# A change to a kernel

A Trainium2 kernel in raw Bass. Each change is traced through the code before it is run; then its result is given, and at the end why.

## The inputs

From the reference program:

~~~python
D_MODEL = 1024
BATCH = 1
SEQ = 512
DEPTH = 1
MIX_WIDTH = D_MODEL
A_HEADS = 4
A_WIDTH = MIX_WIDTH // 2
A_HEAD_DIM = A_WIDTH // A_HEADS
CHUNK = 128
B_WIDTH = MIX_WIDTH - A_WIDTH
CONV_WIDTH = 3
IN_WIDTH = 2 * A_WIDTH + 3 * B_WIDTH
MEM_LEN = 256
X_HEADS = 4
X_HEAD_DIM = D_MODEL // X_HEADS
PEER_HEADS = 8
N_KEYS = 128
N_EXPERTS = N_KEYS * N_KEYS
PEER_TOPK = 16
D_KEY = 256
HALF_KEY = D_KEY // 2
PEER_BLOCK = 128
LN_EPS = 1e-5
DN_ALPHA = (2 * DEPTH) ** 0.25
DN_BETA = (8 * DEPTH) ** -0.25
kernel_name = "hybrid_sgu_shortconv_xattn_peer_deepnorm"
_drawn_inputs = setup_inputs
def setup_inputs(seed: int = 0) -> dict:
    key = jax.random.key(seed)
    ks = jax.random.split(key, 24)
    L, D = DEPTH, D_MODEL
    return {
        "x": _normal(ks[0], (BATCH, SEQ, D), 1.0),
        "mem": _normal(ks[1], (BATCH, MEM_LEN, D), 1.0),
        "w_in": _normal(ks[2], (L, D, IN_WIDTH), D ** -0.5),
        "b_in": _normal(ks[3], (L, IN_WIDTH), 0.02),
        "sgu_g": 1.0 + _normal(ks[4], (L, A_HEADS, A_HEAD_DIM), 0.02),
        "sgu_b": _normal(ks[5], (L, A_HEADS, A_HEAD_DIM), 0.02),
        "w_spatial": _normal(ks[6], (L, A_HEADS, CHUNK, CHUNK), CHUNK ** -0.5),
        "b_spatial": 1.0 + _normal(ks[7], (L, A_HEADS, CHUNK), 0.02),
        "conv_w": _normal(ks[8], (L, CONV_WIDTH, 1, B_WIDTH), CONV_WIDTH ** -0.5),
        "w_mix_out": _normal(ks[9], (L, MIX_WIDTH, D), MIX_WIDTH ** -0.5 * DN_BETA),
        "ln1_g": 1.0 + _normal(ks[10], (L, D), 0.02),
        "ln1_b": _normal(ks[11], (L, D), 0.02),
        "w_xq": _normal(ks[12], (L, D, D), D ** -0.5),
        "w_xkv": jnp.concatenate([_normal(ks[13], (L, D, D), D ** -0.5),
                                  _normal(ks[14], (L, D, D), D ** -0.5 * DN_BETA)], axis=-1),
        "w_xo": _normal(ks[15], (L, D, D), D ** -0.5 * DN_BETA),
        "ln2_g": 1.0 + _normal(ks[16], (L, D), 0.02),
        "ln2_b": _normal(ks[17], (L, D), 0.02),
        "w_pq": _normal(ks[18], (L, D, PEER_HEADS * D_KEY), D ** -0.5),
        "sub_keys": _normal(ks[19], (L, PEER_HEADS, 2, N_KEYS, HALF_KEY), HALF_KEY ** -0.5),
        "w_down": _normal(ks[20], (L, N_EXPERTS, D), D ** -0.5),
        "w_up": _normal(ks[21], (L, N_EXPERTS, D), DN_BETA),
        "ln3_g": 1.0 + _normal(ks[22], (L, D), 0.02),
        "ln3_b": _normal(ks[23], (L, D), 0.02),
    }
def setup_inputs(seed=0):
    import zlib
    import numpy as np
    out = dict(_drawn_inputs(seed))
    spreads = {}
    factors = {'sgu_g': 3.437, 'sgu_b': 3.823, 'b_spatial': 3.081, 'ln3_g': 2.823, 'ln3_b': 2.91}
    for name, (base, spread) in spreads.items():
        noise = np.random.default_rng([zlib.crc32(name.encode()), seed]).standard_normal(out[name].shape)
        drawn = base * np.exp(spread * noise) if base else spread * noise
        out[name] = __import__('jax').numpy.asarray(drawn.astype(out[name].dtype))
    for name, factor in factors.items():
        out[name] = (out[name] * factor).astype(out[name].dtype)
    return out
~~~

## The kernel

This version passes the check below. Parts that the changes do not touch are left out, as marked.

~~~python
import concourse.bass as bass
from concourse import mybir
from contextlib import ExitStack
from itertools import accumulate
F32 = mybir.dt.float32
F32R = mybir.dt.float32r
BF16 = mybir.dt.bfloat16
F16 = mybir.dt.float16
U32 = mybir.dt.uint32
ALU = mybir.AluOpType
ACT = mybir.ActivationFunctionType
AX = mybir.AxisListType
P = 128
D = 1024
S = 512
M = 256
KC = D // P
# ... lines 18 to 23 left out
NK = 128
# ... lines 25 to 37 left out
        self.sem, self.n = sem, 0
# ... lines 39 to 45 left out
class Ring:
# ... lines 47 to 56 left out
    def low_first(self, pool, s):
        pool.wait_ge(self.hi_done, s + 1)
        self.nc.gpsimd.tensor_tensor(self.w_lo[:, s, :], self.raw[:, s, :], self.w_hi[:, s, :].bitcast(F32),
                                     ALU.subtract).then_inc(self.split_done, 1)
def front_parts(nc, sems, t, units, ring, next_ring):
    b_hi, b_lo, ps, ident = t["b_hi"], t["b_lo"], t["ps"], t["ident"]
    ctx = ExitStack()
    with ctx:
        def sb(name, shape, dt=F32):
            return ctx.enter_context(nc.sbuf_tensor(name, shape, dt))
        def sem(name):
            return sems.enter_context(nc.semaphore(name))
        raw, w_hi, w_lo, raw_full, hi_done, split_done = (
            ring.raw, ring.w_hi, ring.w_lo, ring.raw_full, ring.hi_done, ring.split_done)
        with ExitStack() as shared:
            xt_raw, kt, tok = (shared.enter_context(nc.sbuf_tensor(name, shape, F32)) for name, shape in (
# ... lines 73 to 103 left out
        h_t, c_t = xt_raw[:, 4, :], xt_raw[:, 5, :]
# ... lines 105 to 182 left out
        def front_pool(pool):
            def split_low(r, s):
                u = RING * r + s
                held(pool, hi_done, u + 1, passed_pool)
                nc.gpsimd.tensor_tensor(w_lo[:, s, :], raw[:, s, :], w_hi[:, s, :].bitcast(F32),
                                        ALU.subtract).then_inc(split_done, 1)
# ... lines 189 to 198 left out
            for u in range(U_XQ + RING, FRONT_UNITS):
# ... lines 200 to 203 left out
                nc.gpsimd.tensor_tensor(lo, raw[:, u % RING, :], hi.bitcast(F32), ALU.subtract).then_inc(split_done, 1)
# ... lines 205 to 207 left out
        def front_act(act):
            highs = iter(range(FRONT_UNITS))
            def high_parts(until):
                for u in highs:
# ... lines 212 to 221 left out
                    nc.scalar.activation(parts(u)[0], raw[:, s, :], ACT.Copy).then_inc(hi_done, 1)
# ... lines 223 to 225 left out
            nc.scalar.activation(w_hi[:, 0, 0:HALF], raw[:, 0, 0:HALF], ACT.Copy).then_inc(half_hi, 1)
            act.wait_ge(mem_full[0], 16)
            nc.scalar.activation(mem_t_hi[:, 0:2, :], kt[:, 0:2, :], ACT.Copy).then_inc(mem_hi, 1)
            act.wait_ge(raw_full[0], 16)
            nc.scalar.activation(w_hi[:, 0, HALF:], raw[:, 0, HALF:], ACT.Copy).then_inc(hi_done, 1)
            next(highs)
            for i in range(1, KC // 2):
                c = slice(2 * i, 2 * i + 2)
                act.wait_ge(mem_full[i], 16)
                nc.scalar.activation(mem_t_hi[:, c, :], kt[:, c, :], ACT.Copy).then_inc(mem_hi, 1)
            def x_high(i):
                c = slice(i * KC // 2, (i + 1) * KC // 2)
                act.wait_ge(x_full[i], 16)
                nc.scalar.activation(a_hi[:, c, :], xt_raw[:, c, :], ACT.Copy).then_inc(x_hi, 1)
# ... lines 240 to 257 left out
            for b in range(TB):
                act.wait_ge(va_in, b + 1)
                nc.scalar.activation(tok[:, b, :], tok[:, b, :], ACT.Gelu).then_inc(va_gelu, 1)
            act.wait_ge(var_ready, 1)
            nc.scalar.activation(sd[:], vc[:], ACT.Sqrt).then_inc(sd_ready, 1)
            for j in range(4):
                high_parts(U_CONV + 3 * (j + 1) + RING)
                act.wait_ge(z_read, 3 * j + 3)
                nc.scalar.activation(b_hi[:, 4 + j, :], y_t[:, j % 2, :], ACT.Copy).then_inc(yhi_done, 1)
# ... lines 267 to 273 left out
            for j in range(4):
                act.wait_ge(y_made, j + 1)
                nc.scalar.activation(b_hi[:, j, :], y_t[:, j % 2, :], ACT.Copy).then_inc(yhi_done, 1)
# ... lines 277 to 279 left out
            def x1_high(b):
                act.wait_ge(x1_tr, b + 1)
                nc.scalar.activation(a_hi[:, :, b * P:(b + 1) * P],
                                     ps[:, 2 * b:2 * b + 2, :].rearrange("p a (c j) -> p (a c) j", j=P),
                                     ACT.Copy).then_inc(x1_hi, 1)
            def query_out(n):
                e = n if n < KC else XQ_AGAIN[n - KC]
                act.wait_ge(xq_done, n + 1)
                nc.scalar.activation(q_t[:, e, tokens(n // KC)], ps[:, n % 4, 0:S // 2], ACT.Copy).then_inc(q_ready, 1)
            def exponents(b):
# ... lines 290 to 292 left out
                for h in range(XH):
                    nc.scalar.activation(probs[:, b % 2, h, :],
                                         ps[:, pair_bank(b) + h // 2, (h % 2) * M:(h % 2 + 1) * M], ACT.Exp,
                                         bias=nmx[:, b, h:h + 1], scale=XD ** -0.5,
                                         accum_out=sm[:, b, h:h + 1]).then_inc(exp_done, 1)
            def probs_high(b):
                act.wait_ge(p_tr, b + 1)
                nc.scalar.activation(b_hi[:, :, b * P:(b + 1) * P],
                                     ps[:, pair_bank(b):pair_bank(b) + 2, :].rearrange("p a (c j) -> p (a c) j", j=P),
                                     ACT.Copy).then_inc(p_hi, 1)
# ... lines 303 to 310 left out
            def x2_high(b):
                act.wait_ge(x2_tr, b + 1)
                nc.scalar.activation(b_hi[:, :, b * P:(b + 1) * P],
                                     ps[:, pair_bank(b):pair_bank(b) + 2, :].rearrange("p a (c j) -> p (a c) j", j=P),
                                     ACT.Copy).then_inc(x2_hi, 1)
# ... lines 316 to 323 left out
            for m in range(MB):
                nc.scalar.activation(v_hi[:, m, :], ps[:, 4 + 2 * m:6 + 2 * m, :], ACT.Copy).then_inc(vhi_done, 1)
# ... lines 326 to 366 left out
        def front_pe(pe):
# ... lines 368 to 371 left out
            def by_token(u0, n, banks, x_hi_, x_lo_, order, first=0, part_ready=None, blockwise=False, between=None,
                         start_order=None, banks_free=None):
                def part(i, b):
# ... lines 375 to 384 left out
                whole = n - 3 if blockwise else n
# ... lines 386 to 394 left out
                if blockwise:
# ... lines 396 to 404 left out
                    part(i3, b0).then_inc(block_done, 1)
                    part(i1, b3).then_inc(unit_done, 1)
                    part(i2, b2)
                    part(i3, b1).then_inc(block_done, 1)
                    part(i2, b3).then_inc(unit_done, 1)
                    part(i3, b2).then_inc(block_done, 1)
                    part(i3, b3).then_inc(unit_done, 1)
# ... lines 412 to 581 left out
        def front_dve(dve):
            step, added = Count(dve_step), Count(res_added)
            def done():
                dve.wait_ge(dve_step, step.n)
# ... lines 586 to 610 left out
            def variance_wide():
                done()
                nc.vector.tensor_scalar(vc[:], mv[:, :, 1], EPS, None, ALU.add).then_inc(var_ready, 1)
# ... lines 614 to 643 left out
            def normal(b, bank, in_bank, ready):
# ... lines 645 to 648 left out
                nc.vector.scalar_tensor_tensor(out=wide(xres[:, b, :]), in0=x, scalar=rc[:, b:b + 1],
                                               in1=wide(lnb[:]), op0=ALU.mult, op1=ALU.add).then_inc(ready, 1)
            def low_part(lo_, hi_, src, sem_):
                nc.vector.tensor_tensor(lo_, src, hi_.bitcast(F32), ALU.subtract).then_inc(sem_, 1)
# ... lines 653 to 687 left out
            for b in range(TB):
                nc.vector.tensor_tensor(tok[:, b, :], ps[:, b, :], bias_va[:], ALU.add).then_inc(va_in, 1)
# ... lines 690 to 707 left out
            nc.vector.tensor_tensor(tok[:], tok[:], sgu_b[:].unsqueeze(1).broadcast_to([P, TB, HALF]),
                                    ALU.add).then_inc(va_ready, 1)
# ... lines 710 to 714 left out
            for j in range(4):
# ... lines 716 to 718 left out
                nc.vector.tensor_scalar(h_t, ps[:, (4 + 3 * j) % KC, :], bcol[:, 8 + j:9 + j], None,
                                        ALU.add).then_inc(z_read, 1)
                dve.wait_ge(z_read, 3 * j + 1)
                dve.wait_ge(unit_done, U_CONV + 3 * j + 2)
                nc.vector.scalar_tensor_tensor(out=zc[:, 2:], in0=ps[:, (5 + 3 * j) % KC, :],
                                               scalar=bcol[:, 16 + j:17 + j], in1=h_t,
                                               op0=ALU.add, op1=ALU.mult).then_inc(z_read, 1)
# ... lines 726 to 736 left out
                nc.vector.scalar_tensor_tensor(out=y_t[:, j % 2, :], in0=ps[:, (6 + 3 * j) % KC, :],
                                               scalar=bcol[:, 12 + j:13 + j], in1=c_t,
                                               op0=ALU.add, op1=ALU.mult).then_inc(z_read, 1)
# ... lines 740 to 744 left out
            for h in range(AH):
                nc.vector.tensor_tensor(tok[:, h, :].rearrange("p (b j) -> p b j", b=TB),
                                        ps[:, h, :].rearrange("p (b j) -> p b j", b=TB),
                                        bsp[:, h, :].unsqueeze(1).broadcast_to([P, TB, P]), ALU.add).then_inc(mix_read, 1)
            for h in range(AH):
# ... lines 750 to 752 left out
                nc.vector.tensor_tensor(y_t[:, h % 2, :], u_t[:, h, :], tok[:, h, :], ALU.mult).then_inc(y_made, 1)
# ... lines 754 to 850 left out
def first_queries(nc, t, ring, s, pair):
    b_hi, b_lo = t["b_hi"], t["b_lo"]
# ... lines 853 to 876 left out
def top_experts(nc, step, done, k, b, between, gates_read, bank_free, found):
# ... lines 878 to 907 left out
    nc.vector.tensor_tensor(k["ex"][:], top[:], top[:, :, 0:1].broadcast_to([P, PH, TOPK]),
                            ALU.subtract).then_inc(k["exp_in"], 1)
# ... lines 910 to 923 left out
    step(nc.vector.scalar_tensor_tensor(out=i, in0=j, scalar=-6.0, in1=i, op0=ALU.add, op1=ALU.max))
    done()
    step(nc.vector.scalar_tensor_tensor(out=i, in0=ff, scalar=-48.0, in1=i, op0=ALU.add, op1=ALU.max))
# ... lines 927 to 930 left out
    step(nc.vector.scalar_tensor_tensor(out=jp, in0=i, scalar=24.0, in1=j, op0=ALU.add, op1=ALU.add))
    step(nc.vector.scalar_tensor_tensor(out=fb, in0=i, scalar=16.0, in1=fb, op0=ALU.mult, op1=ALU.min))
# ... lines 933 to 959 left out
    step(nc.vector.scalar_tensor_tensor(out=out, in0=k["ex"][:], scalar=scale,
                                        in1=k["gsum"][:].unsqueeze(2).broadcast_to([P, PH, TOPK]),
                                        op0=ALU.mult, op1=ALU.mult))
def score_parts(nc, ctx, t, units, ring, next_ring, room):
    b_hi, b_lo, ps = t["b_hi"], t["b_lo"], t["ps"]
    def sem(name):
        return ctx.enter_context(nc.semaphore(name))
# ... lines 967 to 997 left out
    def scores_pool(pool):
        def split_low(r, s):
            u = RING * r + s
            held(pool, hi_done, u + 1, passed_pool)
            nc.gpsimd.tensor_tensor(w_lo[:, s, :], raw[:, s, :], w_hi[:, s, :].bitcast(F32),
                                    ALU.subtract).then_inc(split_done, 1)
# ... lines 1004 to 1009 left out
    def scores_pe(pe):
# ... lines 1011 to 1045 left out
        for s in range(RING):
# ... lines 1047 to 1049 left out
            else:
                pe.wait_ge(t["gelu_done"], s - DOWN_BANKS + 1)
            down_tile(nc, t, next_ring, s).then_inc(t["down_done"], 1)
    def scores_act(act):
        def high_part(r, s):
# ... lines 1055 to 1057 left out
            nc.scalar.activation(w_hi[:, s, :], raw[:, s, :], ACT.Copy).then_inc(hi_done, 1)
        def queries_out(r, s, first):
# ... lines 1060 to 1063 left out
            nc.scalar.activation(qs[:, s, :], ps[:, 4 + s if first else s, :], ACT.Copy).then_inc(qs_ready, 1)
# ... lines 1065 to 1078 left out
        def done():
            dve.wait_ge(dve_step, steps.n)
# ... lines 1081 to 1097 left out
DB = TB - 1
DT = DB * P
GB = TB - 1
HK = PH * TOPK
TILES = NK
RT = 8
RJ = 2
HT = RT // 2
GSCALE = 2.0 ** 15
W4 = RING
ACTS = 4
ROWS = 4
LEAD = 11
BLOCK_TILES = 32
CHOICE_TILES = 16
EXP_TILE = 6
# ... lines 1114 to 1119 stand in the diff
GG = 4
KEPT = DB - 1
PB = NK // PIECES
XB = 6
XT = 16
T = DT - XT
XQ = P // XT
XM = HK // XQ
# ... lines 1128 to 1136 stand in the diff
DOWN_BANKS = 2
GATE_BANK = 3
PICK_BANK = 5
def down_tile(nc, t, ring, s):
    out, b_hi, b_lo = t["ps"][:, s % DOWN_BANKS, 0:T], t["b_hi"], t["b_lo"]
    for c in range(KC):
        w = slice(c * P, (c + 1) * P)
        nc.tensor.matmul(out, ring.w_hi[:, s, w], b_hi[:, c, 0:T], start=c == 0, stop=False)
        nc.tensor.matmul(out, ring.w_hi[:, s, w], b_lo[:, c, 0:T], start=False, stop=False)
        last = nc.tensor.matmul(out, ring.w_lo[:, s, w], b_hi[:, c, 0:T], start=False, stop=c == KC - 1)
    return last
CHOICE_DOTS = 10
BLOCK_DOTS = tuple(range(1, 17)) + (16,) + tuple(i for i in range(17, 32) for _ in range(1 + (i % 2 == 0 or i == 31)))
X_FIRST = 2 * len(BLOCK_DOTS) + 22
def dot_steps():
    steps = []
    for b in range(DB):
        steps += [LEAD + BLOCK_TILES * b + i for i in BLOCK_DOTS]
    first = LEAD + BLOCK_TILES * DB
    left = NR - len(steps)
    return steps + [first + i * (TILES - first) // left for i in range(left)]
def extra_row(r):
    return r - X_FIRST if X_FIRST <= r < X_FIRST + XM else None
def gathered_row(r):
    return r if r < X_FIRST else r - XM
def program(nc, t, all_units, out, rings):
    b_hi, b_lo, ps, ident = t["b_hi"], t["b_lo"], t["ps"], t["ident"]
# ... lines 1164 to 1166 left out
    with ctx:
        front_sp, front_pool, front_act, front_pe, front_dve = front_parts(nc, ctx, t, all_units, front_ring, query_ring)
        def sb(name, shape, dt=F32):
            return ctx.enter_context(nc.sbuf_tensor(name, shape, dt))
        def sem(name):
            return ctx.enter_context(nc.semaphore(name))
        raw, w_hi, w_lo, raw_full, hi_done, split_done = (
            ring.raw, ring.w_hi, ring.w_lo, ring.raw_full, ring.hi_done, ring.split_done)
        act_t = sb("act_t", [P, ACTS, DT])
# ... lines 1176 to 1183 left out
        fi = ps[:, GATE_BANK, 0:2 * HK].bitcast(U32).rearrange("p (s h i) -> p s h i", s=2, h=PH)
        k = {"v16": t["v16"], "i16": t["i16"], "c0": c0[:], "c1": c1, "top": sb("top", [P, PH, TOPK]),
             "flat": sb("flat", [P, PH, TOPK], U32), "fi": fi,
# ... lines 1187 to 1191 left out
        k["place"] = ps[:, PICK_BANK, 0:2 * HK].rearrange("p (s h i) -> p s h i", s=2, h=PH)
        k["keys"] = ps[:, PICK_BANK, 2 * HK:4 * HK].rearrange("p (h s i) -> p h s i", s=2, h=PH)
        cols = ps[:, PICK_BANK, 0:2 * P].bitcast(F16).rearrange("p (i j) -> p i j", i=4)
        rows = sb("rows", [P, ROWS, D])
# ... lines 1196 to 1204 stand in the diff
        total, spread, centre, eps = (sb(name, [P, TB]) for name in ("total", "spread", "centre", "eps"))
        rc, nt = sb("rc3", [P, TB]), sb("nt3", [P, TB])
        xb_in = b_hi[:, :, DT:].bitcast(F32)
        xb = ps[:, XB:XB + 2, :]
        acc = ps[:, XB:XB + 2, :]
        h_t = c0[:].rearrange("p h c -> p (h c)")[:, 0:HS * DT].rearrange("p (s j) -> p s j", s=HS)
        gate_u = [x[:].rearrange("p b s i -> p (b s i)").rearrange("p (b u j) -> p b u j", b=KEPT, u=GG)
                  for x in (t["v16"], t["i16"])]
        flat_g = gmat[:].rearrange("p b j -> p (b j)")
        xres = flat_g[:, 0:TB * D].rearrange("p (b d) -> p b d", b=TB)
        lng, lnb = flat_g[:, TB * D:TB * D + D], flat_g[:, TB * D + D:TB * D + 2 * D]
# ... lines 1216 to 1221 stand in the diff
        gelu_done = t["gelu_done"]
        act_stored = [sem(f"act_stored{i}") for i in range(ACTS)]
        exp_in, exp_out = sem("exp_in"), sem("exp_out")
        k["exp_in"] = exp_in
        const_full, xb_ready = sem("const_full"), sem("xb_ready")
        experts_ready, row_free = sem("experts_ready"), sem("row3_free")
        row_full = [sem(f"row3_full{i}") for i in range(ROWS)]
        ident_ready, picks_ready, picks_turned = sem("ident_ready"), sem("picks_ready"), sem("picks_turned")
        eq_step, gb_step, gb_ready, half_done, half_free = (
            sem("eq_step"), sem("gb_step"), sem("gb_ready"), sem("half_done"), sem("half_free"))
        gate_stored = sem("gate_stored")
        act_full = [sem(f"act_full{i}") for i in range(HS)]
        gate_full = [sem(f"gate_full{i}") for i in range(2)]
        h_ready, h_hi_done, h_split = sem("h_ready"), sem("h_hi_done"), sem("h_split")
        coef_done, x2_full, ln_full = sem("coef_done"), sem("x2_full"), sem("ln3_full")
# ... lines 1237 to 1242 stand in the diff
        var_ready, sd_ready, res_ready, out_done = sem("var4_ready"), sem("sd4_ready"), sem("res_ready"), sem("out_done")
        dve_step = sem("dve3_step")
        sc_ready, scores_sp, scores_pool, scores_pe, scores_act, scores_dve = score_parts(
            nc, ctx, t, units, query_ring, ring, flat_g[:, 0:8192])
        block = ctx.enter_context(nc.Block())
        dots = dot_steps()
        tail = LEAD + BLOCK_TILES * DB
# ... lines 1250 to 1256 stand in the diff
        def _(sp):
            front_sp(sp)
            scores_sp(sp)
            def load(u):
                sp.wait_ge(split_done, u - W4 + 1)
                src = t["down_t"][u] if u < TILES else t["up_t"][u - TILES]
                sp.dma_start(raw[:, u % W4, :], src).then_inc(raw_full[u % W4], 16)
            def load_act(j):
                if j >= HS:
                    sp.wait_ge(h_split, j - HS + 1)
                sp.wait_ge(act_stored[j % ACTS], 16 * (j // ACTS) + 16)
                sp.dma_start(h_t[:, j % HS, :], t["act_d"][j]).then_inc(act_full[j % HS], 16)
# ... lines 1269 to 1276 left out
            for u in range(TILES):
                sp.wait_ge(gelu_done, u + 1)
                if u == LEAD:
                    for i in range(XQ):
                        sp.dma_start(x_rows[i * XT:(i + 1) * XT], t["x2_d"][KEPT, XS:, :].rearrange(
                            "p (c j) -> p c j", c=KC)).then_inc(x_rows_full, 16)
                if u == ASK_TILE:
                    sp.wait_ge(x_picked, 1)
                    sp.dma_start(t["x_ids_d"], k["flat"][XS:].rearrange("p h k -> p (h k)")).then_inc(x_ids_stored, 16)
# ... lines 1286 to 1299 stand in the diff
                    sp.wait_ge(gate_stored, 16 * PIECES * KEPT)
                    load_gates(0)
                    load_gates(1)
                    for j in range(HS):
                        load_act(j)
            for j in range(HS, 2 * W4):
                load_act(j)
# ... lines 1307 to 1313 stand in the diff
                    sp.wait_ge(h_ready, 2 * late_tiles)
                    sp.dma_start(xres[:, 0:DB, :], t["x2_d"][0:DB].rearrange("b p d -> p b d")).then_inc(x2_full, 16)
                    sp.dma_start(lng, t["ln3_g"].partition_broadcast(P)).then_inc(ln_full, 16)
                    sp.dma_start(lnb, t["ln3_b"].partition_broadcast(P)).then_inc(ln_full, 16)
# ... lines 1318 to 1326 left out
        def _(pool):
            front_pool(pool)
            scores_pool(pool)
            def split_low(u):
                s = u % W4
                pool.wait_ge(hi_done, u + 1)
                nc.gpsimd.tensor_tensor(w_lo[:, s, :], raw[:, s, :], w_hi[:, s, :].bitcast(F32),
                                        ALU.subtract).then_inc(split_done, 1)
            def gather(r):
                j = r % ROWS
                if r >= ROWS:
                    pool.wait_ge(row_free, r - ROWS + 1)
# ... lines 1339 to 1341 left out
                m = r - NR if r >= NR else gathered_row(r)
                ids = expert[:, m:m + 1] if x is None else x_expert[:, x:x + 1]
                nc.gpsimd.indirect_dma_start(rows[:, j, :], None, t["w_down"] if r < NR else t["w_up"],
                                             bass.IndirectOffsetOnAxis(ap=ids, axis=0)).then_inc(row_full[j], 16)
            nc.gpsimd.memset(act_t[:, :, T:], GSCALE).then_inc(act_const, 1)
            for u in range(TILES):
# ... lines 1348 to 1354 left out
            for j in range(TILES):
                if j == 0:
                    for m in range(ROWS - 1):
                        gather(NR + m)
                if j + ROWS - 1 < HK:
                    gather(NR + ROWS - 1 + j)
        @block.scalar
        def _(act):
            front_act(act)
            scores_act(act)
            def high_part(u):
                act.wait_ge(raw_full[u % W4], 16 * (u // W4) + 16)
                act.wait_ge(tile_done, u - W4 + 1)
                nc.scalar.activation(w_hi[:, u % W4, :], raw[:, u % W4, :], ACT.Copy).then_inc(hi_done, 1)
            def gelu(u):
                act.wait_ge(tile_done, u + 1)
                if u >= ACTS:
                    act.wait_ge(act_stored[u % ACTS], 16 * (u // ACTS))
                nc.scalar.activation(act_t[:, u % ACTS, 0:T], ps[:, u % DOWN_BANKS, 0:T], ACT.Gelu).then_inc(gelu_done, 1)
# ... lines 1374 to 1376 left out
            def gate_out(b, rho):
                for i in range(2):
                    act.wait_ge(half_done, halves * b + 2 * rho + i + 1)
                    c = slice(RT * rho + HT * i, RT * rho + HT * i + HT)
                    nc.scalar.activation(gmat[:, :, c].rearrange("p b j -> p j b"),
                                         ps[:, GATE_BANK + i, :].rearrange("p (j b) -> p j b", j=HT),
                                         ACT.Copy).then_inc(half_free, 1)
            def store_piece(b, i):
                if i == 0:
                    act.wait_ge(half_free, halves * (b + 1))
                act.dma_start(t["gate_d"][b, :, PB * i * P:(PB * i + PB) * P],
                              gmat[:, PB * i:PB * i + PB, :].rearrange("p b j -> p (b j)")).then_inc(gate_stored, 16)
            def h_high(j):
# ... lines 1390 to 1397 stand in the diff
                b, i = divmod(u - LEAD, BLOCK_TILES)
                if u == W4 - 1:
                    act.wait_ge(xb_full, 16)
                    act.wait_ge(sc_ready, NS)
                    nc.scalar.activation(ident_h[:], ident[:], ACT.Copy).then_inc(ident_ready, 1)
                    nc.scalar.activation(xb.rearrange("p i (c j) -> p (i c) j", j=P), xb_in, ACT.Copy
                                         ).then_inc(xb_ready, 1)
                if u == EXP_TILE + 1:
                    exponent(1)
                if u >= LEAD and b < DB and i == EXP_TILE:
                    exponent(b + 2)
                if u >= LEAD and b < DB and i >= CHOICE_TILES and ROUNDS * b + i - CHOICE_TILES < last_round:
# ... lines 1410 to 1418 stand in the diff
                    for piece in STORES[i]:
                        store_piece(b - 1, piece)
                if u == PRODUCT_TILE + 2:
                    h_high(0)
                    h_high(1)
            act.wait_ge(row_free, NR)
            nc.scalar.activation(coef, dn[:], ACT.Gelu).then_inc(coef_done, 1)
            nc.scalar.activation(sd[:], gate[:, 0, 0:TB], ACT.Sqrt)
            h_high(2)
            for j in range(TILES):
                if j + 3 < TILES:
                    h_high(j + 3)
                if j + W4 < TILES:
                    high_part(TILES + j + W4)
# ... lines 1433 to 1435 left out
            def moments(i, x):
                junk = rows[:, i, :].rearrange("p (i c) -> p i c", i=2)
                nc.scalar.activation(junk, x, ACT.Copy, accum_out=total[:, i:i + 1]).then_inc(act_step, 1)
                act.wait_ge(act_step, 3 * i - 2)
                nc.scalar.activation(centre[:, i:i + 1], total[:, i:i + 1], ACT.Copy, scale=-1.0 / D
                                     ).then_inc(act_step, 1)
                act.wait_ge(act_step, 3 * i - 1)
                nc.scalar.activation(junk, x, ACT.Square, bias=centre[:, i:i + 1], accum_out=spread[:, i:i + 1]
# ... lines 1444 to 1447 left out
            act.wait_ge(row_free, NR + HK)
            for b in range(DB):
# ... lines 1450 to 1452 left out
        def _(pe):
            front_pe(pe)
            scores_pe(pe)
            def turn_picks(b):
# ... lines 1457 to 1462 left out
                last.then_inc(picks_turned, 1)
# ... lines 1464 to 1495 left out
            for u in range(W4, TILES):
# ... lines 1497 to 1500 left out
                pe.wait_ge(gelu_done, u - DOWN_BANKS + 1)
                down_tile(nc, t, ring, u % W4).then_inc(tile_done, 1)
# ... lines 1503 to 1507 left out
            pe.wait_ge(half_free, halves * DB)
            def up_part(j, b):
                s = (TILES + j) % W4
                hh, hl = h_slot(b_hi, j % W4), h_slot(b_lo, j % W4)
                for h in range(2):
# ... lines 1513 to 1516 left out
                    last = nc.tensor.matmul(o, hl[:, b, :], w_hi[:, s, c], start=False, stop=j == TILES - 1)
                return last
            for j in range(TILES - BY_BLOCK):
                pe.wait_ge(split_done, TILES + j + 1)
                pe.wait_ge(h_split, j + 1)
                for b in range(DB) if j else (1, 2, 0):
                    if j == 0 and b == 0:
                        pe.wait_ge(gelu_done, TILES)
                    last = up_part(j, b)
                last.then_inc(tile_done, 1)
            for b in range(DB):
                for j in range(TILES - BY_BLOCK, TILES):
                    if b == 0:
                        pe.wait_ge(split_done, TILES + j + 1)
                        pe.wait_ge(h_split, j + 1)
# ... lines 1532 to 1534 left out
        def _(dve):
            front_dve(dve)
            scores_dve(dve)
            step_count = Count(dve_step)
            step = step_count.up
            def done():
                dve.wait_ge(dve_step, step_count.n)
            def dot(r):
# ... lines 1543 to 1571 stand in the diff
                step(nc.vector.tensor_tensor(part[:, 2], left, part[:, 1], ALU.subtract))
                done()
            def extra_ready(e):
                rho = last_round + e
                dve.wait_ge(half_done, 2 * rho)
                tok = slice(RT * e, RT * e + RT)
# ... lines 1578 to 1582 left out
                step(nc.vector.tensor_tensor(x_eq_b, many, over(cols[:, 1, at]), ALU.is_equal))
                step(nc.vector.tensor_tensor(x_eq_a[:, rho % 2], many, over(cols[:, 0, at]), ALU.is_equal))
                done()
                for part in range(3):
                    step(nc.vector.tensor_tensor(x_gb[:, part], x_eq_b, over(x_part[:, part, tok]), ALU.mult))
                done()
                dve.sem_inc(gb_ready, 1)
            def dots_until(m):
                while made[0] < m:
                    dot(made[0])
# ... lines 1593 to 1601 stand in the diff
                nc.vector.scalar_tensor_tensor(out=of[:, KEPT, :], in0=of[:, KEPT, :], scalar=1.0 / GSCALE,
# ... lines 1603 to 1610 stand in the diff
                nc.vector.tensor_tensor(w_lo[:, s, :], raw[:, s, :], w_hi[:, s, :].bitcast(F32),
                                        ALU.subtract).then_inc(split_done, 1)
            def row(j):
                r = NR + j
                dve.wait_ge(row_full[r % ROWS], 16 * (r // ROWS) + 16)
                dve.wait_ge(row_free, r)
                nc.vector.scalar_tensor_tensor(out=acc, in0=rows[:, r % ROWS, :].rearrange("p (i c) -> p i c", i=2),
                                               scalar=coef[:, j:j + 1], in1=acc, op0=ALU.mult, op1=ALU.add
                                               ).then_inc(row_free, 1)
            def split_low(u):
                s = u % W4
                dve.wait_ge(hi_done, u + 1)
                nc.vector.tensor_tensor(w_lo[:, s, :], raw[:, s, :], w_hi[:, s, :].bitcast(F32),
                                        ALU.subtract).then_inc(split_done, 1)
# ... lines 1625 to 1627 left out
            step(nc.vector.scalar_tensor_tensor(out=ef, in0=k["ab"][:, 0].rearrange("p h k -> p (h k)"),
                                                scalar=float(NK), in1=k["ab"][:, 1].rearrange("p h k -> p (h k)"),
                                                op0=ALU.mult, op1=ALU.add))
# ... lines 1631 to 1637 left out
            for b in range(DB):
# ... lines 1639 to 1647 left out
                nc.vector.tensor_tensor(picks[:, 3], gparts[:, 0], picks[:, 2], ALU.subtract).then_inc(picks_ready, 1)
# ... lines 1649 to 1654 left out
                dve.wait_ge(picks_turned, b + 1)
                for i in range(ROUNDS - XROUNDS if b == KEPT else ROUNDS):
# ... lines 1657 to 1660 left out
                    tok = slice(RT * i, RT * i + RT)
                    of = [cols[:, j, tok].rearrange("p (g j) -> p g j", j=RJ).unsqueeze(2).broadcast_to(
                        [P, RT // RJ, P, RJ]) for j in range(4)]
                    many = numbers[:].unsqueeze(1).broadcast_to([P, RT // RJ, P, RJ])
                    nc.vector.tensor_tensor(eq_b[:], many, of[1], ALU.is_equal).then_inc(eq_step, 1)
                    nc.vector.tensor_tensor(eq_a[:, q], many, of[0], ALU.is_equal).then_inc(eq_step, 1)
                    dve.wait_ge(eq_step, 2 * rho + 1)
                    nc.vector.tensor_tensor(gb[:, q, 0], eq_b[:], of[2], ALU.mult).then_inc(gb_step, 1)
                    nc.vector.tensor_tensor(gb[:, q, 1], eq_b[:], of[3], ALU.mult).then_inc(gb_step, 1)
# ... lines 1670 to 1674 left out
            for u in range(tail, TILES):
# ... lines 1676 to 1681 left out
                if u == PRODUCT_TILE:
                    dve.wait_ge(half_free, halves * DB)
                    for j in range(3):
                        product(j)
                if u == SPLIT_TILE:
                    dve.wait_ge(split_done, SPLIT_TILE + W4 - 1)
# ... lines 1688 to 1692 left out
            dve.wait_ge(row_free, NR)
# ... lines 1694 to 1718 left out
            def normal(i, b):
# ... lines 1720 to 1724 left out
                for c in columns(i):
                    nc.vector.scalar_tensor_tensor(out=xres[:, b, c], in0=xres[:, b, c], scalar=rc[:, i:i + 1],
                                                   in1=lnb[:, c], op0=ALU.mult, op1=ALU.add).then_inc(res_ready, 1)
            def gathered_statistics():
                dve.wait_ge(row_free, NR + HK)
# ... lines 1730 to 1735 left out
                nc.vector.tensor_scalar(vc[:, 0:1], mv[:, 1:2], EPS, None, ALU.add).then_inc(var_ready, 1)
# ... lines 1737 to 1768 left out
def build(nc, ins, out):
    ctx = ExitStack()
    with ctx:
        def sb(name, shape, dt=F32):
            return ctx.enter_context(nc.sbuf_tensor(name, shape, dt))
        t = dict(ins)
        t["x2_d"] = nc.dram_tensor("x2_d", (TB, P, D), F32, kind="Internal").ap()
        t["act_d"] = nc.dram_tensor("act_d", (TILES, P, DT), F32, kind="Internal").ap()
        t["x_ids_d"] = nc.dram_tensor("x_ids_d", (XT, HK), U32, kind="Internal").ap()
        t["x_act_d"] = nc.dram_tensor("x_act_d", (XT, HK), F32, kind="Internal").ap()
# ... lines 1779 to 1781 left out
        t["ps"] = ctx.enter_context(nc.psum_tensor("ps", [P, 8, HALF], F32))
# ... lines 1783 to 1785 left out
        t["gelu_done"] = ctx.enter_context(nc.semaphore("gelu3_done"))
# ... lines 1787 to 1791 left out
        t["b_hi"] = sb("b_hi", [P, KC, S], F32R)
        t["b_lo"] = sb("b_lo", [P, KC, S], F32R)
# ... lines 1794 to 1840 left out
~~~

## The check

Each version is built for the chip and then run in the instruction-level simulator with its race detector on. The run must end, and the outputs must be finite and agree with the reference within bounds. A version can fail by a data race, a semaphore race, a deadlock, NaN or inf, wrong values, a read of memory that it has not written, or a refusal by the build. The simulator fills memory that was never written with NaN and refuses most reads of bytes that still belong to an earlier tile.

## Change 1, to the kernel above

~~~diff
--- before.py
+++ after.py
@@ -1114,6 +1114,7 @@
 TURN_TILE = 14
 SPLIT_TILE = 120
 ROUNDS = P // RT
+HELD = TILES - ACTS
 PIECES = 16
 STORES = ((0, 1), (2, 3)) + tuple((i,) for i in range(4, PIECES))
 HS = 5
@@ -1128,9 +1129,11 @@
 XS = P - XT
 XROUNDS = XT // RT
 NR = HK + XM
-ASK_TILE, DOT_TILE, COEF_TILE = 90, 109, 113
-X_ROUND_TILES = (116, 119)
-PRODUCT_TILE = 121
+X_BANK = 2
+X_CHUNKS = ((0, 4), (4, 6), (6, 8))
+ASK_TILE, COPY_TILE, DOT_TILE, COEF_TILE = 90, 92, 108, 112
+X_ROUND_TILES = (114, 117)
+PRODUCT_TILE = 119
 BY_BLOCK = 3
 ROW_EVERY = 16
 GATHERED_NORM = 121
@@ -1196,9 +1199,11 @@
         expert, gate, dn = t["expert"], t["gate"], t["dn"]
         ef = gparts[:, 2].rearrange("p h k -> p (h k)")
         coef = gparts[:, 0].rearrange("p h k -> p (h k)")
-        x_expert, x_dots, x_coef = sb("x_expert", [P, XM], U32), sb("x_dots", [P, XM]), sb("x_coef", [P, 3, XT])
+        x_expert, x_dots, x_coef = sb("x_expert", [P, XM], U32), sb("x_dots", [P, 3, XM]), sb("x_coef", [P, 2, XT])
         x_part = sb("x_part", [P, 3, XT], BF16)
         x_rows = b_lo[:, :, DT:].bitcast(F32)
+        x_by = (ps[:, X_BANK, :].rearrange("p (c j) -> p c j", j=P),
+                ps[:, PICK_BANK, 2 * P:].rearrange("p (c j) -> p c j", j=P), x_rows[:, 6:8, :])
         x_eq_a, x_eq_b = eq_a[:].bitcast(BF16), eq_b[:].bitcast(BF16)
         x_gb = gb[:].rearrange("p q i g n j -> p (q i) g n j").bitcast(BF16)
         bst, mv, vc, sd = sb("bst3", [P, 2, 6]), sb("mv3", [P, 2]), sb("vc3", [P, TB]), sb("sd3", [P, TB])
@@ -1216,6 +1221,8 @@
         late_tiles = (TB + 2) * D // P
         def columns(i):
             return [slice(0, HALF), slice(HALF, D)] if i == TB - 1 else [slice(0, D)]
+        def h_part(j):
+            return (h_t[:, j % HS, :] if j < HELD else act_t[:, j % ACTS, :]).rearrange("p (b j) -> p b j", b=DB)
         def h_slot(of, s):
             return of[:, DB * (s % 2):DB * (s % 2) + DB, DT:] if s < 2 else of[:, DB * (s % 2):DB * (s % 2) + DB, 0:P]
         tile_done = t["down_done"]
@@ -1237,6 +1244,7 @@
         xb_full = sem("xb_full")
         act_const, x_rows_full = sem("act_const"), sem("x_rows_full")
         x_picked, x_ids_stored, x_ids_full = sem("x_picked"), sem("x_ids_stored"), sem("x_ids_full")
+        x_copied, x_summed = sem("x_copied"), sem("x_summed")
         x_gelu, x_act_stored, x_act_full = sem("x_gelu"), sem("x_act_stored"), sem("x_act_full")
         block_done, res_added = sem("block4_done"), sem("res4_added")
         act_step = sem("act4_step")
@@ -1250,7 +1258,7 @@
         def asked(step):
             in_rounds = step < tail and (step - LEAD) % BLOCK_TILES >= CHOICE_TILES
             return max(LEAD, step + (2 if in_rounds else 1))
-        gathers = [asked(dots[m - ROWS]) if m >= ROWS else LEAD for m in range(NR)]
+        gathers = [asked(dots[m - ROWS]) if m >= ROWS else LEAD + m for m in range(NR)]
         last_round = ROUNDS * DB - XROUNDS
         halves = 2 * ROUNDS
         @block.sync
@@ -1286,14 +1294,8 @@
                 if u == ASK_TILE + 1:
                     sp.wait_ge(x_ids_stored, 16)
                     sp.dma_start(x_expert[:], t["x_ids_d"].rearrange("t (q m) -> q t m", q=XQ)).then_inc(x_ids_full, 16)
-                if u == DOT_TILE + 1:
-                    sp.wait_ge(x_gelu, 1)
-                    sp.dma_start(t["x_act_d"].rearrange("t (q m) -> q t m", q=XQ), x_dots[:]).then_inc(x_act_stored, 16)
-                if u == DOT_TILE + 2:
-                    sp.wait_ge(x_act_stored, 16)
-                    sp.dma_start(x_coef[:, 0], t["x_act_d"].rearrange("t k -> k t"),
-                                 allow_slow_non_contiguous=True).then_inc(x_act_full, 16)
-                sp.dma_start(t["act_d"][u], act_t[:, u % ACTS, :]).then_inc(act_stored[u % ACTS], 16)
+                if u < HELD:
+                    sp.dma_start(t["act_d"][u], act_t[:, u % ACTS, :]).then_inc(act_stored[u % ACTS], 16)
                 load(u + 2 * W4)
                 if u == TILES - 24:
                     sp.wait_ge(picks_ready, DB)
@@ -1307,7 +1309,8 @@
             load_gates(2)
             for j in range(TILES - 2 * W4):
                 load(TILES + j + 2 * W4)
-                load_act(j + 2 * W4)
+                if j + 2 * W4 < HELD:
+                    load_act(j + 2 * W4)
                 if j % GG == GG - 1 and j // GG + 3 < TILES // GG:
                     load_gates(j // GG + 3)
                 if j == TILES - 24:
@@ -1390,8 +1393,7 @@
                 act.wait_ge(h_ready, 2 * j + 2)
                 if j >= 2:
                     act.wait_ge(tile_done, TILES + max(0, j - W4 + 1))
-                nc.scalar.activation(h_slot(b_hi, j % W4), h_t[:, j % HS, :].rearrange("p (b j) -> p b j", b=DB),
-                                     ACT.Copy).then_inc(h_hi_done, 1)
+                nc.scalar.activation(h_slot(b_hi, j % W4), h_part(j), ACT.Copy).then_inc(h_hi_done, 1)
             for u in range(TILES):
                 gelu(u)
                 high_part(u + W4)
@@ -1410,9 +1412,18 @@
                     if b and i == CHOICE_TILES:
                         act.wait_ge(gate_stored, 16 * PIECES * b)
                     gate_out(b, i - CHOICE_TILES)
+                if u == COPY_TILE:
+                    act.wait_ge(x_rows_full, 16 * XQ)
+                    nc.scalar.activation(x_by[0], x_rows[:, 0:4, :], ACT.Copy).then_inc(x_copied, 1)
                 if u == DOT_TILE:
-                    act.wait_ge(row_free, X_FIRST + XM)
-                    nc.scalar.activation(x_dots[:], x_dots[:], ACT.Gelu).then_inc(x_gelu, 1)
+                    act.wait_ge(x_summed, 1)
+                    nc.scalar.activation(x_dots[:, 0], x_dots[:, 0], ACT.Gelu).then_inc(x_gelu, 1)
+                    act.wait_ge(x_gelu, 1)
+                    act.dma_start(t["x_act_d"].rearrange("t (q m) -> q t m", q=XQ), x_dots[:, 0]).then_inc(x_act_stored, 16)
+                if u == DOT_TILE + 1:
+                    act.wait_ge(x_act_stored, 16)
+                    act.dma_start(x_coef[:, 0], t["x_act_d"].rearrange("t k -> k t"),
+                                  allow_slow_non_contiguous=True).then_inc(x_act_full, 16)
                 if u in X_ROUND_TILES:
                     gate_out(KEPT, ROUNDS - XROUNDS + X_ROUND_TILES.index(u))
                 if u >= LEAD + BLOCK_TILES and b < DB and i < len(STORES):
@@ -1543,29 +1554,44 @@
                 j, x = r % ROWS, extra_row(r)
                 dve.wait_ge(row_full[j], 16 * (r // ROWS) + 16)
                 if x is None:
-                    row, by, m = rows[:, j, :].rearrange("p (i c) -> p i c", i=2), xb, gathered_row(r)
-                    into = dn[:, m:m + 1]
-                else:
-                    if x == 0:
-                        dve.wait_ge(x_rows_full, 16 * XQ)
-                    row, by = rows[:, j, :].rearrange("p (c j) -> p c j", c=KC), x_rows
-                    into = x_dots[:, x:x + 1]
-                nc.vector.scalar_tensor_tensor(out=row, in0=row, scalar=1.0, in1=by, op0=ALU.mult, op1=ALU.mult,
-                                               accum_out=into).then_inc(row_free, 1)
+                    row, m = rows[:, j, :].rearrange("p (i c) -> p i c", i=2), gathered_row(r)
+                    nc.vector.scalar_tensor_tensor(out=row, in0=row, scalar=1.0, in1=xb, op0=ALU.mult, op1=ALU.mult,
+                                                   accum_out=dn[:, m:m + 1]).then_inc(row_free, 1)
+                    return
+                if x == 0:
+                    dve.wait_ge(x_rows_full, 16 * XQ)
+                    step(nc.vector.tensor_copy(x_by[1], x_rows[:, 4:6, :]))
+                    done()
+                    dve.wait_ge(x_copied, 1)
+                for i, (c0_, c1_) in enumerate(X_CHUNKS):
+                    row = rows[:, j, :].rearrange("p (c j) -> p c j", c=KC)[:, c0_:c1_, :]
+                    product_of = nc.vector.scalar_tensor_tensor(out=row, in0=row, scalar=1.0, in1=x_by[i], op0=ALU.mult,
+                                                                op1=ALU.mult, accum_out=x_dots[:, i, x:x + 1])
+                    if i < 2:
+                        step(product_of)
+                    else:
+                        product_of.then_inc(row_free, 1)
+                if x == XM - 1:
+                    done()
+                    dve.wait_ge(row_free, r + 1)
+                    step(nc.vector.tensor_tensor(x_dots[:, 0], x_dots[:, 0], x_dots[:, 1], ALU.add))
+                    done()
+                    nc.vector.tensor_tensor(x_dots[:, 0], x_dots[:, 0], x_dots[:, 2], ALU.add).then_inc(x_summed, 1)
             def extra_parts():
-                c, left, part = x_coef[:, 0], x_coef[:, 1], x_part
+                part = x_part
+                whole, left = (ps[:, X_BANK, i * XT:(i + 1) * XT] for i in range(2))
                 tok = slice(XS, P)
-                step(nc.vector.tensor_copy(left, cols[:, 2, tok]))
-                done()
-                step(nc.vector.tensor_tensor(left, left, cols[:, 3, tok], ALU.add))
+                step(nc.vector.tensor_copy(x_coef[:, 1], cols[:, 2, tok]))
+                done()
+                step(nc.vector.tensor_tensor(left, x_coef[:, 1], cols[:, 3, tok], ALU.add))
                 dve.wait_ge(x_act_full, 16)
                 done()
-                step(nc.vector.scalar_tensor_tensor(out=x_coef[:, 2], in0=left, scalar=1.0 / GSCALE, in1=c,
+                step(nc.vector.scalar_tensor_tensor(out=whole, in0=left, scalar=1.0 / GSCALE, in1=x_coef[:, 0],
                                                     op0=ALU.mult, op1=ALU.mult))
                 done()
-                step(nc.vector.tensor_copy(part[:, 0], x_coef[:, 2]))
-                done()
-                step(nc.vector.tensor_tensor(left, x_coef[:, 2], part[:, 0], ALU.subtract))
+                step(nc.vector.tensor_copy(part[:, 0], whole))
+                done()
+                step(nc.vector.tensor_tensor(left, whole, part[:, 0], ALU.subtract))
                 done()
                 step(nc.vector.tensor_copy(part[:, 1], left))
                 done()
@@ -1593,9 +1619,12 @@
                     made[0] += 1
             def product(j):
                 s, g = j % HS, j // GG
-                dve.wait_ge(act_full[s], 16 * (j // HS) + 16)
+                if j < HELD:
+                    dve.wait_ge(act_full[s], 16 * (j // HS) + 16)
+                else:
+                    dve.wait_ge(gelu_done, j + 1)
                 dve.wait_ge(gate_full[g % 2], 16 * (g // 2) + 16)
-                of = h_t[:, s, :].rearrange("p (b j) -> p b j", b=DB)
+                of = h_part(j)
                 nc.vector.scalar_tensor_tensor(out=of[:, 0:KEPT, :], in0=of[:, 0:KEPT, :], scalar=1.0 / GSCALE,
                                                in1=gate_u[g % 2][:, :, j % GG, :], op0=ALU.mult, op1=ALU.mult
                                                ).then_inc(h_ready, 1)
@@ -1603,8 +1632,8 @@
                                                in1=gmat[:, j, :], op0=ALU.mult, op1=ALU.mult).then_inc(h_ready, 1)
             def low(j):
                 dve.wait_ge(h_hi_done, j + 1)
-                nc.vector.tensor_tensor(h_slot(b_lo, j % W4), h_t[:, j % HS, :].rearrange("p (b j) -> p b j", b=DB),
-                                        h_slot(b_hi, j % W4).bitcast(F32), ALU.subtract).then_inc(h_split, 1)
+                nc.vector.tensor_tensor(h_slot(b_lo, j % W4), h_part(j), h_slot(b_hi, j % W4).bitcast(F32), ALU.subtract
+                                        ).then_inc(h_split, 1)
             def split_low(u):
                 s = u % W4
                 dve.wait_ge(hi_done, u + 1)
~~~

### Trace

1. Diff, hunk by hunk.
- Constants: `HELD = 124`; X_BANK 2 and `X_CHUNKS`; tile numbers of the extra-token work move (DOT 108, COEF 112, rounds 114/117, PRODUCT 119).
- Buffers: `x_dots` [P,3,16], `x_coef` [P,2,16]; `x_by` views bank 2, the upper half of bank 5, and `x_rows[:, 6:8]`.
- `h_part(j)`: `h_t` slot below 124, `act_t` slot from 124.
- Semaphores `x_copied`, `x_summed`.
- `gathers`: the first four now at LEAD+m.
- SP: no activation store or load from 124; two x DMAs leave it.
- ACT: bank 2 copy at 92, Gelu and store at 108, reload at 109, `h_high` through `h_part`.
- DVE: three-piece dots, sum, `extra_parts` through bank 2, `product` and `low` through `h_part`.

2. Held tiles, counts. Stores run for u=0..123, so slot 3 gets u=3,7,...,123, 31 stores, 496. `load_act(123)` waits 16*30+16=496: equal. `gelu(124)` waits `act_stored[0] >= 16*31=496`; slot 0 had u=0..120, 31 stores: equal. `gelu(127)` also waits 496. W4 is RING; `h_slot` and its modulus fit four, and the guard `j + 2 * W4 < HELD` stops loads at 123 for any ring length.

3. Held tiles, data. `product(124)` waits `gelu_done >= 125`, then works in place on `act_t[:, 0, :]`. Does a later gelu overwrite it? The last user of slot 0 is u=124, of slot 3 u=127, so no. Could an old store still be reading? `gelu(124)` waited for the 31st store, and `gelu_done` carries that. Columns 368..383 hold the Pool memset of GSCALE; every gelu writes only `0:T`, so the constant stays. The wait on `act_const` is in left-out lines; the full-row stores needed that ordering, and it reaches DVE through store, gelu and `gelu_done`. Shapes: `act_t` and `h_t` rows are both 384 wide, viewed [P,3,128]. `h_high` waits `h_ready >= 2j+2`, `low` waits `h_hi_done`: the chain does not depend on which buffer is used.

4. First gathers. m=0..3 go at 11,12,13,14; m=4 has `asked(dots[0]=12)=13`, m=5 has 14. The list is not monotone. Does that break the order? The consuming Pool lines are left out. With a running pointer, m=4 goes at 14 after m=3. With an equality test, gather 4 precedes gather 3: it waits `row_free >= 1`, set by dot 0, whose row was asked at 11; it uses slot 0 while gather 3 uses slot 3, with separate `row_full`. Dot 3 stands at step 15, after both. ACT's `exponent(2)` at tile 17 needs DVE past only the first few dots. Neither form hangs or mixes slots.

5. When do the extra dots run? `BLOCK_DOTS` has 16+1+15+8=40 entries, so X_FIRST=102 and XM=16: r=102..117. In block 2 the indices are 22..37, i=20..30, steps 95..105. COPY_TILE 92 lies before, DOT_TILE 108 after.

6. Bank 2. ACT writes [P,4,128] = 512 fp32, one bank, after `x_rows_full >= 128` (eight DMAs). Does another engine use bank 2 then? Down tiles use 0 and 1, gate rounds 3 and 4, picks 5, xb 6 and 7. Earlier score users precede it: by tile 92 ACT has passed `half_done` waits, fed by PE rounds that follow DVE's `gb_ready`. Some PSUM names at 1187 to 1191 are left out. DVE reads only after `x_copied >= 1`. The up phase reaches PSUM behind `pe.wait_ge(half_free, halves * DB)` = 96, and the last `half_free` follows the x rounds, which follow `extra_parts`. Closed.

7. Bank 5, upper half. `k["keys"]` lies in 256:512, exactly under `x_by[1]`. Is it live at step 95? Picks of block 2 turn at i=14 (tile 89), before the rounds; key selection precedes that turn, and no later block follows. `cols` holds 4*128 fp16 = 256 words, 0:256, so the copy leaves it whole for `extra_parts`. PE does not write bank 5 again before the up phase. DVE waits `done()` before reading its copy.

8. Operand rules. The Trainium skill's PSUM page allows VectorE one PSUM tensor input and 4-byte writes. Dots: `row` SBUF, `x_by[i]` PSUM or SBUF. `left = x_coef[:,1] + cols[:,3]`: one PSUM input, which explains the copy of `cols[:,2]`. `whole = left * x_coef[:,0]`: one. `left = whole - part[:,0]`: one. Outputs in bank 2 are fp32. Columns 0:32 were `x_by[0]`, whose last read is dot 117 on DVE itself. Dependent pairs have `done()` between them.

9. Row reuse. Pieces 0 and 1 count on `dve_step`, only piece 2 on `row_free`. Can a gather overwrite the row while piece 0 still runs? Pool waits on the third piece. The Trainium skill's VectorE page says the next op does not start until the pipe empties, and its PSUM page calls the queue strict FIFO; the VectorE page warns about same-engine read-after-write, but the pieces touch disjoint columns (0:4, 4:6, 6:8) and disjoint accumulators. Piece 2's completion therefore stands behind the others. How the detector credits this is the residual risk.

10. Sum and Gelu. At x=15, `done()` covers pieces 0 and 1 of all rows, `row_free >= 118` covers piece 2. The first add has `done()`, the second raises `x_summed`. ACT waits it, applies Gelu in place, waits `x_gelu`, stores, and at 109 waits 16 before the reload; DVE waits `x_act_full`. The DRAM round trip is ordered, and the DMA operand keeps its [128,16] shape.

11. Hang check. ACT at 108 needs dot 117. Its gather has `asked(103)=105`; Pool there needs high parts ACT already issued. Rounds 0..13 of block 2 drain at ACT tiles 91..104. DVE at 112 needs ACT 109. PRODUCT_TILE 119 needs `half_free` 96 from ACT tile 117; it now precedes SPLIT_TILE 120, while Pool still splits, so PE can reach 117. `h_high(0)` at 121 needs `h_ready` from 119. The x-round placement on PE and DVE is left out; the moved constants keep their spacing except COEF to first round, 3 to 2, still positive.

12. `low(0)` and `low(1)` write `b_lo[:, 0:6, DT:]`, which was `x_rows`. ACT's read of 0:4 closed by `x_copied`; DVE's own read of 4:6 is closed by `done()`. Net SBUF growth is 64 bytes per partition (+128, -64); the total cannot be formed.

13. Weighing: no printed fault found. The riskiest new access is the reuse of bank 2 and the key half of bank 5, closed by `dve.wait_ge(x_copied, 1)` and `pe.wait_ge(half_free, halves * DB)`. Left over are the three-piece row release and unseen lines. The forecast is a pass.

Verdict before the run: it passes the check (chance of passing: 77 in 100).

### Result

The version passed the check. It also gave the right result on a Trainium2 chip.

## Why change 1 passed

A near version failed with a data race:

~~~text
PsumBankConflict: PSUM bank conflict (core 0): DVE READ(ps) and the earlier Activation WRITE(ps) both use PSUM bank 5, partitions 0-31, and nothing orders them: the earlier instruction is Activation instruction #492 and engine DVE is only synchronized with Activation instructions through #479.
Prior Instruction I-4096 : ACT Activation out=[dt.float32@ps_set+2816:[[4096, 128], [1, 256]]] in=[dt.float32@b_lo_set+2432:[[4096, 128], [512, 2], [1, 128]], 0, 1, 0] func=ActivationFunctionType.Copy  update:S[x_copied]++1
[cut]
~~~

From that version to this one:

~~~diff
--- before.py
+++ after.py
@@ -1415,7 +1415,5 @@
                 if u == COPY_TILE:
                     act.wait_ge(x_rows_full, 16 * XQ)
-                    act.wait_ge(picks_turned, DB)
-                    for (c0_, c1_), by in zip(X_CHUNKS[0:2], x_by):
-                        nc.scalar.activation(by, x_rows[:, c0_:c1_, :], ACT.Copy).then_inc(x_copied, 1)
+                    nc.scalar.activation(x_by[0], x_rows[:, 0:4, :], ACT.Copy).then_inc(x_copied, 1)
                 if u == DOT_TILE:
                     act.wait_ge(x_summed, 1)
@@ -1562,5 +1560,8 @@
                     return
                 if x == 0:
-                    dve.wait_ge(x_copied, 2)
+                    dve.wait_ge(x_rows_full, 16 * XQ)
+                    step(nc.vector.tensor_copy(x_by[1], x_rows[:, 4:6, :]))
+                    done()
+                    dve.wait_ge(x_copied, 1)
                 for i, (c0_, c1_) in enumerate(X_CHUNKS):
                     row = rows[:, j, :].rearrange("p (c j) -> p c j", c=KC)[:, c0_:c1_, :]
~~~

The tightest place is PSUM bank 5. It holds `cols` in words 0:256 and, new here, `x_by[1]` in words 256:512. VectorE keeps reading `cols` through the one-hot rounds of the last block, so disjoint columns do not help: the Trainium skill's PSUM page counts collisions by bank and 32-partition quadrant, reads included.

What keeps it right is that VectorE writes that half itself: `step(nc.vector.tensor_copy(x_by[1], x_rows[:, 4:6, :]))`, then `done()`. Writer and `cols` readers share one queue. Activation fills only bank 2, which VectorE first reads after `dve.wait_ge(x_copied, 1)`.

The near version let Activation fill both views. Its message shows an Activation write at `ps_set+2816`, which is 5*512+256, from `b_lo_set+2432`, which is 4*512+384: exactly `x_rows[:, 4:6, :]` into bank 5. `act.wait_ge(picks_turned, DB)` ordered that write after TensorE's turn of the picks and what came before it, but not against VectorE's later reads of `cols`. `dve.wait_ge(x_copied, 2)` stood before the first extra dot, while VectorE was synchronized with Activation only through #479 and the write was #492. The reading instruction is not named in the uncut part; likely a round operand taken from `cols`. The rule comes from the message and agrees with the skill page.

The trace in hindsight. The forecast was right. Its reasons are partly complete: step 6 closes bank 2 as far as the printed lines show, but step 7 argues about columns and key lifetime in bank 5, without the rule that two engines may not use the bank in the same 32-partition quadrants unless the two are ordered.

Step 13 is false where bank 5's half is "closed by `dve.wait_ge(x_copied, 1)`": `x_copied` counts only the copy into bank 2. Bank 5 is kept by the VectorE copy and `done()`.

Step 9 leans on the pipe emptying; the same page says an op that is not held starts earlier. The simulator's pass settles the detector's view of the row release. The chip gave the right result.

Steps 3, 4, 6, 7 and 11 lean partly on left-out lines: the `act_const` wait, Pool's gather loop, the PSUM names at 1187 to 1191, the picks and the x-round placement.

To carry over. When a buffer moves into spare columns of a PSUM bank, list every engine that touches any column of that bank in the same 32-partition quadrants at that time; either the new writer is the engine already reading there, or the two must be ordered, as by a semaphore.
